# Final-pass down projection and LayerNorm reworked in token halves, with a new second-LayerNorm output path, Pool DMAs split in four, and a larger deferred share of the previous pass

A Trainium2 kernel in raw Bass for eight cores, reviewed for correctness before it was run.

## The reference

~~~python
import math
import jax, jax.numpy as jnp
from jax import lax
import numpy as np
D_MODEL = 1024
BATCH = 4
SEQ = 8192
DEPTH = 1
D_A = D_MODEL
D_B = D_MODEL
CONV_A_WIDTH = 3
CONV_B_WIDTH = 31
D_FF = 4 * D_MODEL
N_GROUPS = 16
LN_EPS = 1e-5
ALPHA = (2.0 * DEPTH) ** 0.25
BETA = (8.0 * DEPTH) ** -0.25
W_IN_COLS = 3 * D_A + 2 * D_B + 2 * D_MODEL
kernel_name = "hybrid_shortconv_conformer_gated_deepnorm"
def layernorm(x, gamma, beta):
    xf = x.astype(jnp.float32)
    mu = jnp.mean(xf, axis=-1, keepdims=True)
    var = jnp.mean(jnp.square(xf - mu), axis=-1, keepdims=True)
    y = (xf - mu) * lax.rsqrt(var + LN_EPS)
    y = y * gamma.astype(jnp.float32) + beta.astype(jnp.float32)
    return y.astype(x.dtype)
def causal_depthwise_conv(x, w):
    k = w.shape[0]
    c = x.shape[-1]
    return lax.conv_general_dilated(
        x, w[:, None, :].astype(x.dtype),
        window_strides=(1,),
        padding=[(k - 1, 0)],
        dimension_numbers=("NWC", "WIO", "NWC"),
        feature_group_count=c,
    )
def setup_inputs(seed: int = 0) -> dict:
    key = jax.random.key(seed)
    ks = jax.random.split(key, 20)
    f32 = jnp.float32
    nrm = lambda k, shape, scale: jax.random.normal(k, shape, f32) * scale
    return {
        "x": jax.random.normal(ks[0], (BATCH, SEQ, D_MODEL), f32),
        "w_in": nrm(ks[1], (D_MODEL, W_IN_COLS), D_MODEL ** -0.5),
        "conv_a_w": nrm(ks[2], (CONV_A_WIDTH, D_A), CONV_A_WIDTH ** -0.5),
        "w_out_a": nrm(ks[3], (D_A, D_MODEL), BETA * D_A ** -0.5),
        "conv_b_w": nrm(ks[4], (CONV_B_WIDTH, D_B), CONV_B_WIDTH ** -0.5),
        "conv_b_bias": nrm(ks[5], (D_B,), 0.02),
        "ln_b_gamma": 1.0 + nrm(ks[6], (D_B,), 0.02),
        "ln_b_beta": nrm(ks[7], (D_B,), 0.02),
        "w_out_b": nrm(ks[8], (D_B, D_MODEL), BETA * D_B ** -0.5),
        "w_o": nrm(ks[9], (D_MODEL, D_MODEL), BETA * D_MODEL ** -0.5),
        "ln1_gamma": 1.0 + nrm(ks[10], (D_MODEL,), 0.02),
        "ln1_beta": nrm(ks[11], (D_MODEL,), 0.02),
        "w_up": nrm(ks[12], (D_MODEL, D_FF), D_MODEL ** -0.5),
        "w_down": nrm(ks[13], (D_FF, D_MODEL), BETA * D_FF ** -0.5),
        "ln2_gamma": 1.0 + nrm(ks[14], (D_MODEL,), 0.02),
        "ln2_beta": nrm(ks[15], (D_MODEL,), 0.02),
    }
def token_mixer(x, w_in, conv_a_w, w_out_a, conv_b_w, conv_b_bias,
                ln_b_gamma, ln_b_beta, w_out_b, w_o):
    p = jnp.einsum("bsd,dc->bsc", x, w_in)
    splits = np.cumsum([D_A, D_A, D_A, D_B, D_B, D_MODEL])
    b_a, c_a, v_a, val_b, gate_b, g_a, g_b = jnp.split(p, splits, axis=-1)
    y_a = b_a * causal_depthwise_conv(c_a * v_a, conv_a_w)
    y_a = jnp.einsum("bsc,cd->bsd", y_a, w_out_a)
    u = val_b * jax.nn.sigmoid(gate_b)
    u = causal_depthwise_conv(u, conv_b_w) + conv_b_bias.astype(u.dtype)
    u = jax.nn.silu(layernorm(u, ln_b_gamma, ln_b_beta))
    y_b = jnp.einsum("bsc,cd->bsd", u, w_out_b)
    merged = jax.nn.sigmoid(g_a) * y_a + jax.nn.sigmoid(g_b) * y_b
    return jnp.einsum("bsd,de->bse", merged, w_o)
def channel_mixer(x, w_up, w_down):
    h = jnp.square(jax.nn.relu(jnp.einsum("bsd,df->bsf", x, w_up)))
    return jnp.einsum("bsf,fd->bsd", h, w_down)
def reference(x, w_in, conv_a_w, w_out_a, conv_b_w, conv_b_bias, ln_b_gamma,
              ln_b_beta, w_out_b, w_o, ln1_gamma, ln1_beta, w_up, w_down,
              ln2_gamma, ln2_beta):
    alpha = jnp.asarray(ALPHA, dtype=x.dtype)
    for _ in range(DEPTH):
        mix = token_mixer(x, w_in, conv_a_w, w_out_a, conv_b_w, conv_b_bias,
                          ln_b_gamma, ln_b_beta, w_out_b, w_o)
        x = layernorm(alpha * x + mix, ln1_gamma, ln1_beta)
        ff = channel_mixer(x, w_up, w_down)
        x = layernorm(alpha * x + ff, ln2_gamma, ln2_beta)
    return x
~~~

## The kernel before

This version passed the check below.

~~~python
from contextlib import ExitStack
import numpy as np
import concourse.bass as bass
import concourse.mybir as mybir
from concourse.bass_utils import run_bass_kernel_spmd
F32 = mybir.dt.float32
BF16 = mybir.dt.bfloat16
AF = mybir.ActivationFunctionType
ALU = mybir.AluOpType
D = 1024
SEQ = 8192
BATCH = 4
NCORES = 8
TOK = 4096
T = 512
NPASS = TOK // T
HL = 32
KB = 31
KA = 3
KS = 8
RW = T + 4 * KS - 4
NREP = 3
NTT = 3
ALPHA = float(2.0 ** 0.25)
EPS = 1e-5
NS = 4
WPAD = 64
NMAIN = 8
B0, S30, WO0, A0, UP0, DN0 = 0, 4, 12, 14, 20, 28
NBLK = 36
class Sched:
    def __init__(self, nc, stack):
        self.nc = nc
        self.stack = stack
        self.sems = []
        self.streams = {k: [] for k in ("pe", "act", "dve", "pool", "sp")}
        self.eng_sem = {k: self.new_sem("e_" + k) for k in self.streams}
        self.eng_cnt = {k: 0 for k in self.streams}
        self.waited = {k: {} for k in self.streams}
        self.dma_cnt = {}
        self.buf_w = {}
        self.buf_r = {}
    def new_sem(self, name):
        h = self.stack.enter_context(self.nc.semaphore(name))
        self.sems.append(h)
        return len(self.sems) - 1
    def _waits(self, eng, reads, writes):
        deps = {}
        def add(tok):
            k, v = tok
            if eng == "pe" and k == self.eng_sem["pe"]:
                return
            if deps.get(k, 0) < v:
                deps[k] = v
        for b in reads:
            if b in self.buf_w:
                add(self.buf_w[b])
        for b in writes:
            if b in self.buf_w:
                add(self.buf_w[b])
            for tok in self.buf_r.get(b, {}).items():
                add(tok)
        out = []
        wd = self.waited[eng]
        for k, v in deps.items():
            if wd.get(k, 0) < v:
                wd[k] = v
                out.append((k, v))
        return out
    def _commit(self, tok, reads, writes):
        for b in reads:
            d = self.buf_r.setdefault(b, {})
            if d.get(tok[0], 0) < tok[1]:
                d[tok[0]] = tok[1]
        for b in writes:
            self.buf_w[b] = tok
            self.buf_r[b] = {}
    def op(self, eng, fn, reads=(), writes=()):
        waits = self._waits(eng, reads, writes)
        self.eng_cnt[eng] += 1
        tok = (self.eng_sem[eng], self.eng_cnt[eng])
        self.streams[eng].append((waits, fn, (tok[0], 1)))
        self._commit(tok, reads, writes)
    def dma(self, eng, semkey, out, in_, reads=(), writes=()):
        waits = self._waits(eng, reads, writes)
        self.dma_cnt[semkey] = self.dma_cnt.get(semkey, 0) + 16
        tok = (semkey, self.dma_cnt[semkey])
        self.streams[eng].append(
            (waits, (lambda e, o=out, i=in_: e.dma_start(out=o, in_=i)), (semkey, 16)))
        self._commit(tok, reads, writes)
    def dma_batch(self, eng, semkey, pairs, reads=(), writes=()):
        waits = self._waits(eng, reads, writes)
        for out, in_ in pairs:
            self.dma_cnt[semkey] = self.dma_cnt.get(semkey, 0) + 16
            self.streams[eng].append(
                (waits, (lambda e, o=out, i=in_: e.dma_start(out=o, in_=i)), (semkey, 16)))
            waits = []
        self._commit((semkey, self.dma_cnt[semkey]), reads, writes)
    def final_wait(self, eng, toks):
        self.streams[eng].append((list(toks), None, None))
    def emit(self, eng, e):
        for waits, fn, inc in self.streams[eng]:
            for k, v in waits:
                e.wait_ge(self.sems[k], v)
            if fn is None:
                continue
            ins = fn(e)
            if inc is not None:
                ins.then_inc(self.sems[inc[0]], inc[1])
def build_nc():
    nc = bass.Bass("TRN2", target_bir_lowering=False)
    xblk = nc.dram_tensor("xblk", [NPASS, 128, 8, T], F32, kind="ExternalInput").ap()
    xh = nc.dram_tensor("xh", [128, 8, HL], F32, kind="ExternalInput").ap()
    wblk = nc.dram_tensor("wblk", [NBLK, 128, 4096], F32, kind="ExternalInput").ap()
    cwb_d = nc.dram_tensor("cwb", [128, 8, 4 * KS], F32, kind="ExternalInput").ap()
    ident4_d = nc.dram_tensor("ident4", [128, 32], F32, kind="ExternalInput").ap()
    cwa_d = nc.dram_tensor("cwa", [128, 8, KA], F32, kind="ExternalInput").ap()
    pv_d = nc.dram_tensor("pv", [128, 7, 8], F32, kind="ExternalInput").ap()
    u0d = nc.dram_tensor("u0d", [8, 128, HL + TOK], BF16).ap()
    yblk = nc.dram_tensor("yblk", [NPASS, 128, 8, T], F32, kind="ExternalOutput").ap()
    wbf = nc.dram_tensor("wbf", [NBLK, 128, 4096 + WPAD], BF16).ap()[:, :, 0:4096]
    with ExitStack() as st:
        def sb(name, shape, dt):
            return st.enter_context(nc.sbuf_tensor(name, shape, dt))
        xbf = [sb(f"xbf{i}", [128, 8, T], BF16) for i in range(2)]
        xhbf = sb("xhbf", [128, 8, HL], BF16)
        tA = [sb(f"tA{i}", [128, T], F32) for i in range(4)]
        sgt = [sb(f"sgt{i}", [128, T], F32) for i in range(2)]
        cvb = [sb(f"cvb{i}", [128, T + 2], BF16) for i in range(2)]
        cvh = sb("cvh", [128, 8, 2], BF16)
        cwrep = sb("cwrep", [128, 8, 4 * KS, 32], BF16)
        rep = [sb(f"rep{i}", [128, 4, RW], BF16) for i in range(NREP)]
        apre = sb("apre", [128, 8, T], BF16)
        u = sb("u", [128, 8, T], F32)
        sq = [sb(f"sq{i}", [128, T], F32) for i in range(2)]
        sumS = [sb(f"sumS{i}", [128, T], F32) for i in range(2)]
        sumQ = [sb(f"sumQ{i}", [128, T], F32) for i in range(2)]
        sbf = [sb(f"sbf{i}", [128, T], BF16) for i in range(2)]
        mu = [sb(f"mu{i}", [128, T], F32) for i in range(2)]
        rstd = [sb(f"rstd{i}", [128, T], F32) for i in range(2)]
        tt = [sb(f"tt{i}", [128, T], F32) for i in range(NTT)]
        bx = sb("bx", [128, 8, T], BF16)
        res = sb("res", [128, 8, T], F32)
        h = sb("h", [128, 32, T], BF16)
        xft = [sb(f"xft{i}", [128, T], F32) for i in range(4)]
        wsl = [sb(f"wsl{i}", [128, 4096], BF16) for i in range(NS)]
        cwa = sb("cwa_s", [128, 8, KA], F32)
        pv = sb("pv_s", [128, 7, 8], F32)
        ones = sb("ones", [128, 128], BF16)
        ps = [st.enter_context(nc.psum_tensor(f"ps{i}", [128, T], F32)) for i in range(8)]
        ident4 = xft[0][:, 0:32]
        hsm = [xft[1][:, HL * i:HL * i + HL] for i in range(2)]
        u0h = [cvb[1][:, HL * i:HL * i + HL] for i in range(8)]
        ust = [(apre[:, k, :], ("apre", k)) for k in range(8)]
        for k in range(16):
            o = (k % 2) * (T // 2)
            ust.append((res[:, k // 2, o:o + T // 2].bitcast(BF16), ("ust", k)))
        cwb = sq[1][:, 0:8 * 4 * KS].rearrange("p (j k) -> p j k", k=4 * KS)
        S = Sched(nc, st)
        wsem = [S.new_sem(f"w{i}") for i in range(NS)]
        wcsem = [S.new_sem(f"wc{i}") for i in range(NS)]
        castsem = [S.new_sem(f"c{i}") for i in range(NBLK)]
        xbsem = [S.new_sem(f"xb{i}") for i in range(2)]
        xhsem = S.new_sem("xh")
        xfsem = [S.new_sem(f"xf{i}") for i in range(8)]
        osem = [S.new_sem(f"o{i}") for i in range(NTT)]
        csem = [S.new_sem(f"k{i}") for i in range(5)]
        repsem = [S.new_sem(f"rp{i}") for i in range(NREP)]
        udsem = [[S.new_sem(f"ud{p}_{i}") for i in range(8)] for p in range(2)]
        uhsem = [S.new_sem(f"uh{i}") for i in range(8)]
        xasem = S.new_sem("xa")
        wasem = S.new_sem("wa")
        bsem = [S.new_sem(f"b{i}") for i in range(4)]
        LATE = 3
        seq = [A0 + k for k in range(6)]
        for i in range(NPASS):
            seq += [S30 + k for k in range(8)] + [WO0, WO0 + 1]
            if i < NPASS - 1:
                seq += [A0 + k for k in range(6)]
            else:
                seq += [DN0 + k for k in range(8 - LATE, 8)]
            seq += [UP0 + k for k in range(8)]
            seq += [DN0 + k for k in range(8 - LATE if i == NPASS - 2 else 8)]
        wstate = {"next_load": 0, "use": 0}
        occ = []
        seen = {}
        for blk in seq:
            occ.append(seen.get(blk, 0))
            seen[blk] = occ[-1] + 1
        BG = {b: 0 for b in list(range(A0, A0 + 6)) + list(range(S30, S30 + 4))}
        BG.update({UP0 + k: 1 for k in range(3)})
        BG.update({DN0 + k: 2 for k in range(2, 5)})
        STORE = {b: 0 for b in range(S30 + 4, A0)}
        STORE.update({b: 1 for b in range(UP0 + 3, DN0 + 2)})
        STORE.update({DN0 + k: 2 for k in range(5, 8)})
        def convert(*blks):
            for blk in blks:
                S.dma("pool", castsem[blk], wbf[blk], wblk[blk], writes=[("wbf", blk)])
        def w_load(L):
            blk, s = seq[L], L % NS
            if occ[L] < BG[blk] if blk in BG else occ[L] <= STORE[blk]:
                S.dma("pool", wcsem[s], wsl[s][:], wblk[blk], writes=[("wsl", s)])
            else:
                S.dma("sp", wsem[s], wsl[s][:], wbf[blk],
                      reads=[("wbf", blk)], writes=[("wsl", s)])
        def w_next(expect):
            n = wstate["use"]
            assert seq[n] == expect, (n, seq[n], expect)
            wstate["use"] += 1
            lim = min(n + NS - 1, len(seq) - 1)
            while wstate["next_load"] <= lim:
                w_load(wstate["next_load"])
                wstate["next_load"] += 1
            if expect in STORE and occ[n] == STORE[expect]:
                S.dma("sp", castsem[expect], wbf[expect], wsl[n % NS][:],
                      reads=[("wsl", n % NS)],
                      writes=[("wbf", expect)])
            return n % NS
        rot = {}
        def rt(name, n):
            v = rot.get(name, 0)
            rot[name] = (v + 1) % n
            return v
        held = set()
        busy = set()
        bank_state = {"n": 0}
        def nb():
            for _ in range(NMAIN):
                b = bank_state["n"]
                bank_state["n"] = (b + 1) % NMAIN
                if b not in held and b not in busy:
                    busy.add(b)
                    return b
            raise RuntimeError("no free PSUM bank")
        def rel(*bs):
            for b in bs:
                busy.discard(b)
        def mm(bank_ap, pairs, reads, writes, start=True, stop=True):
            def fn(e, pairs=pairs, bank_ap=bank_ap, start=start, stop=stop):
                last = None
                n = len(pairs)
                for idx, (l, r) in enumerate(pairs):
                    last = e.matmul(bank_ap, lhsT=l, rhs=r,
                                    start=(start and idx == 0), stop=(stop and idx == n - 1))
                return last
            S.op("pe", fn, reads=reads, writes=writes)
        def act(out, in_, func, reads, writes, bias=0.0, scale=1.0):
            S.op("act", lambda e: e.activation(out=out, in_=in_, func=func, bias=bias, scale=scale),
                 reads=reads, writes=writes)
        def tten(eng, out, in0, in1, op, reads, writes):
            S.op(eng, lambda e: e.tensor_tensor(out=out, in0=in0, in1=in1, op=op),
                 reads=reads, writes=writes)
        def tsc(eng, out, in0, s1, s2, op0, op1, reads, writes):
            if s2 is None:
                S.op(eng, lambda e: e.tensor_scalar(out=out, in0=in0, scalar1=s1, scalar2=None, op0=op0),
                     reads=reads, writes=writes)
            else:
                S.op(eng, lambda e: e.tensor_scalar(out=out, in0=in0, scalar1=s1, scalar2=s2,
                                                    op0=op0, op1=op1),
                     reads=reads, writes=writes)
        def stt(out, in0, scalar, in1, op0, op1, reads, writes):
            S.op("dve", lambda e: e.scalar_tensor_tensor(out=out, in0=in0, scalar=scalar, in1=in1,
                                                         op0=op0, op1=op1),
                 reads=reads, writes=writes)
        def copy(eng, out, in_, reads, writes):
            S.op(eng, lambda e: e.tensor_copy(out=out, in_=in_), reads=reads, writes=writes)
        def wk(s, kc, q):
            return wsl[s][:, kc * 512 + q * 128: kc * 512 + (q + 1) * 128]
        hB = [h[:, 8 * m:8 * m + 8, :].rearrange("p a n -> p (a n)") for m in range(4)]
        def hk(m):
            return [("h", f) for f in range(8 * m, 8 * m + 8)]
        def wB(j, kc, which):
            o = kc * 512 + ((j % 2) * 2 + which) * 128
            return hB[j // 2][:, o:o + 128]
        def F_gate(i, j, bv, bgk):
            r = rt("sgt", 2)
            act(sgt[r][:], ps[bgk][:, :], AF.Tanh, reads=[("ps", bgk)], writes=[("sgt", r)], scale=0.5)
            ub, uid = ust[rt("ust", 24)]
            stt(ub, sgt[r][:], 1.0, ps[bv][:, :], ALU.add, ALU.mult,
                reads=[("ps", bv), ("sgt", r)], writes=[uid])
            rel(bv, bgk)
            S.dma("sp", udsem[i % 2][j], u0d[j, :, HL + i * T:HL + (i + 1) * T], ub,
                  reads=[uid], writes=[("u0d", i % 2, j)])
        def F_mm(i, j, bv, bgk):
            for which, b in ((0, bv), (1, bgk)):
                mm(ps[b][:, :], [(wB(j, kc, which), xbf[i % 2][:, kc, :]) for kc in range(8)],
                   reads=hk(j // 2) + [("xbf", i % 2)], writes=[("ps", b)])
        def F_halo(j):
            hv, hg = nb(), nb()
            for which, b in ((0, hv), (1, hg)):
                mm(ps[b][:, 0:HL], [(wB(j, kc, which), xhbf[:, kc, :]) for kc in range(8)],
                   reads=hk(j // 2) + ["xhbf"], writes=[("ps", b)])
            rh = rt("hsm", 2)
            act(hsm[rh], ps[hg][:, 0:HL], AF.Tanh, reads=[("ps", hg)], writes=[("hsm", rh)], scale=0.5)
            ru = rt("u0h", 8)
            stt(u0h[ru], hsm[rh], 1.0, ps[hv][:, 0:HL], ALU.add, ALU.mult,
                reads=[("ps", hv), ("hsm", rh)], writes=[("u0h", ru)])
            rel(hv, hg)
            S.dma("sp", uhsem[j], u0d[j, :, 0:HL], u0h[ru], reads=[("u0h", ru), ("cvb", 1)],
                  writes=[("u0dh", j)])
        FO = (2, 3, 4, 5, 6, 7, 0, 1)
        def stage_F(k, each=None):
            i = FO[k]
            js = range(8)
            if k == 0:
                js = range(2, 8)
                bks = [(nb(), nb()) for _ in range(2)]
                for j in range(2):
                    for which, b in enumerate(bks[j]):
                        mm(ps[b][:, :], [(wB(j, kc, which), xbf[i % 2][:, kc, :]) for kc in range(4)],
                           reads=["w0a", "x0a"], writes=[("ps", b)], start=True, stop=False)
                for j in range(2):
                    for which, b in enumerate(bks[j]):
                        mm(ps[b][:, :], [(wB(j, kc, which), xbf[i % 2][:, kc, :]) for kc in range(4, 8)],
                           reads=hk(0) + [("xbf", i % 2)], writes=[("ps", b)], start=False, stop=True)
                    F_gate(i, j, *bks[j])
            for j in js:
                bv, bgk = nb(), nb()
                F_mm(i, j, bv, bgk)
                F_gate(i, j, bv, bgk)
                if i == 0:
                    F_halo(j)
                if each is not None:
                    each(j)
        def spread(i, j):
            r = (8 * i + j) % NREP
            src = u0d[j].rearrange("(g c) n -> c g n", c=32)
            c0 = i * T + 1
            S.dma_batch("sp", repsem[r],
                        [(rep[r][32 * t:32 * t + 32, :, :], src[:, :, c0 + t:c0 + t + RW])
                         for t in range(4)],
                        reads=[("u0d", i % 2, j)] + ([("u0dh", j)] if i == 0 else []),
                        writes=[("rep", r)])
        def add(out, in0, in1, reads, writes):
            tten("dve", out, in0, in1, ALU.add, reads=reads, writes=writes)
        def bf16_sum(src, reads):
            r = rt("sbf", 2)
            add(sbf[r][:], src[0], src[1], reads=reads, writes=[("sbf", r)])
            return r
        class Stats:
            def __init__(self, k):
                self.k = k
                self.first = None
            def take(self, n, val, valid, sqv, sqid, eng="dve"):
                k = self.k
                if n == 0:
                    self.first = (val, valid, sqv, sqid)
                elif n == 1:
                    v0, i0, s0, q0 = self.first
                    tten(eng, sumQ[k][:], s0, sqv, ALU.add, reads=[q0, sqid], writes=[("sumQ", k)])
                    add(sumS[k][:], v0, val, reads=[i0, valid], writes=[("sumS", k)])
                elif n < 7:
                    tten(eng, sumQ[k][:], sumQ[k][:], sqv, ALU.add, reads=[("sumQ", k), sqid],
                         writes=[("sumQ", k)])
                    add(sumS[k][:], sumS[k][:], val, reads=[("sumS", k), valid], writes=[("sumS", k)])
                else:
                    self.rs = bf16_sum((sumS[k][:], val), [("sumS", k), valid])
                    self.rq = bf16_sum((sumQ[k][:], sqv), [("sumQ", k), sqid])
            def finish(self, li):
                bm, be = nb(), nb()
                for r, b in ((self.rs, bm), (self.rq, be)):
                    mm(ps[b][:, :], [(ones[:, :], sbf[r][:])], reads=[("sbf", r), "ones"],
                       writes=[("ps", b)])
                ln_finalize(bm, be, li)
                rel(bm, be)
        def conv(i, j, st_):
            r = (8 * i + j) % NREP
            b = nb()
            def fn(e, r=r, b=b, j=j):
                last = None
                for k in range(KS):
                    for g in range(4):
                        last = e.matmul(ps[b][32 * g:32 * g + 32, :],
                                        lhsT=cwrep[:, j, g * KS + k, :],
                                        rhs=rep[r][:, g, 4 * k:4 * k + T],
                                        start=(k == 0), stop=(k == KS - 1),
                                        tile_position=(0, 32 * g))
                return last
            S.op("pe", fn, reads=[("rep", r), "cwrep"], writes=[("ps", b)])
            act(u[:, j, :], ps[b][:, :], AF.Identity, reads=[("ps", b), "cst"], writes=[("u", j)],
                bias=pv[:, 0, j:j + 1])
            q = rt("sq", 2)
            act(sq[q][:], ps[b][:, :], AF.Square, reads=[("ps", b), "cst"], writes=[("sq", q)],
                bias=pv[:, 0, j:j + 1])
            rel(b)
            if j + NREP < 8:
                spread(i, j + NREP)
            elif i < NPASS - 1:
                spread(i + 1, j + NREP - 8)
            st_.take(j, u[:, j, :], ("u", j), sq[q][:], ("sq", q))
        def ln_finalize(bm, be, li):
            act(mu[li][:], ps[bm][:, :], AF.Copy, reads=[("ps", bm)], writes=[("mu", li)])
            act(rstd[li][:], ps[bm][:, :], AF.Square, reads=[("ps", bm)], writes=[("rstd", li)])
            stt(rstd[li][:], ps[be][:, :], EPS, rstd[li][:], ALU.add, ALU.subtract,
                reads=[("ps", be), ("rstd", li)], writes=[("rstd", li)])
            act(rstd[li][:], rstd[li][:], AF.Ln, reads=[("rstd", li)], writes=[("rstd", li)])
            act(rstd[li][:], rstd[li][:], AF.Exp, reads=[("rstd", li)], writes=[("rstd", li)], scale=-0.5)
        def ln_center(eng, src, srcid, li):
            r = rt("tt", NTT)
            tten(eng, tt[r][:], src, mu[li][:], ALU.subtract,
                 reads=[srcid, ("mu", li)], writes=[("tt", r)])
            tten(eng, tt[r][:], tt[r][:], rstd[li][:], ALU.mult,
                 reads=[("tt", r), ("rstd", li)], writes=[("tt", r)])
            return r
        def lnc_apply(j, eng="pool"):
            r = ln_center(eng, u[:, j, :], ("u", j), 0)
            def fin():
                act(bx[:, j, :], tt[r][:], AF.Silu, reads=[("tt", r), "cst"], writes=[("bx", j)],
                    bias=pv[:, 2, j:j + 1], scale=pv[:, 1, j:j + 1])
            return fin
        def ln1_apply(R, e_, eng="pool", late=False):
            buf, bid = R
            r = ln_center(eng, buf[:, e_, :], (bid, e_), 0)
            def fin():
                act(bx[:, e_, :], tt[r][:], AF.Identity, reads=[("tt", r), "cst"], writes=[("bx", e_)],
                    bias=pv[:, 4, e_:e_ + 1], scale=pv[:, 3, e_:e_ + 1])
                if late:
                    tsc("dve", buf[:, e_, :], tt[r][:], pv[:, 3, e_:e_ + 1], pv[:, 4, e_:e_ + 1],
                        ALU.mult, ALU.add, reads=[("tt", r), "cst"], writes=[(bid, e_)])
                else:
                    act(buf[:, e_, :], tt[r][:], AF.Identity, reads=[("tt", r), "cst"], writes=[(bid, e_)],
                        bias=pv[:, 4, e_:e_ + 1], scale=pv[:, 3, e_:e_ + 1])
            return fin
        def ln2_apply(i, R, e_, eng="pool"):
            buf, bid = R
            r = ln_center(eng, buf[:, e_, :], (bid, e_), 1)
            def fin():
                act(tt[r][:], tt[r][:], AF.Identity, reads=[("tt", r), "cst"], writes=[("tt", r)],
                    bias=pv[:, 6, e_:e_ + 1], scale=pv[:, 5, e_:e_ + 1])
                S.dma("act", osem[r], yblk[i, :, e_, :], tt[r][:],
                      reads=[("tt", r)], writes=[("y", i, e_)])
            return fin
        def ln2_last(i, R):
            buf, bid = R
            eng = ["pool" if e_ % 3 == 2 else "dve" for e_ in range(7)] + ["pool"]
            def sub(e_):
                tten(eng[e_], buf[:, e_, :], buf[:, e_, :], mu[1][:], ALU.subtract,
                     reads=[(bid, e_), ("mu", 1)], writes=[(bid, e_)])
            order = [0, 2, 1, 5, 3, 7, 4, 6]
            for e_ in (0, 2, 1, 5, 3):
                sub(e_)
            for n, e_ in enumerate(order):
                if e_ in (7, 4, 6):
                    sub(e_)
                tten(eng[e_], buf[:, e_, :], buf[:, e_, :], rstd[1][:], ALU.mult,
                     reads=[(bid, e_), ("rstd", 1)], writes=[(bid, e_)])
                act(buf[:, e_, :], buf[:, e_, :], AF.Identity, reads=[(bid, e_), "cst"],
                    writes=[(bid, e_)], bias=pv[:, 6, e_:e_ + 1], scale=pv[:, 5, e_:e_ + 1])
                S.dma("sp", osem[n % NTT], yblk[i, :, e_, :], buf[:, e_, :],
                      reads=[(bid, e_)], writes=[("y", i, e_)])
        ln_fin = []
        def ln_flush(keep=0):
            while len(ln_fin) > keep:
                ln_fin.pop(0)()
        def stage_S1A(i, first, j):
            xb = xbf[i % 2]
            ra = rt("tA", 4)
            rc = rt("cvb", 2)
            c = cvb[rc]
            cid = ("cvb", rc)
            h0 = None
            for w3 in range(3):
                q = 3 * j + w3
                if q % 4 == 0:
                    stage_S1A.s = w_next(A0 + q // 4)
                s = stage_S1A.s
                b = nb()
                mm(ps[b][:, :], [(wk(s, kc, q % 4), xb[:, kc, :]) for kc in range(8)],
                   reads=[("wsl", s), ("xbf", i % 2)], writes=[("ps", b)])
                b2 = None
                if first and w3 < 2:
                    b2 = nb()
                    mm(ps[b2][:, 0:HL], [(wk(s, kc, q % 4), xhbf[:, kc, :]) for kc in range(8)],
                       reads=[("wsl", s), "xhbf"], writes=[("ps", b2)])
                if w3 == 0:
                    act(tA[ra][:], ps[b][:, :], AF.Copy, reads=[("ps", b)], writes=[("tA", ra)])
                    rel(b)
                    if first:
                        h0 = rt("hsm", 2)
                        act(hsm[h0], ps[b2][:, 0:HL], AF.Copy, reads=[("ps", b2)], writes=[("hsm", h0)])
                        rel(b2)
                elif w3 == 1:
                    if first:
                        tten("dve", cvh[:, j, :], ps[b2][:, HL - 2:HL], hsm[h0][:, HL - 2:HL], ALU.mult,
                             reads=[("ps", b2), ("hsm", h0)], writes=[("cvh", j)])
                        rel(b2)
                    copy("dve", c[:, 0:2], cvh[:, j, :], reads=[("cvh", j)], writes=[cid])
                    tten("dve", c[:, 2:2 + T], ps[b][:, :], tA[ra][:], ALU.mult,
                         reads=[("ps", b), ("tA", ra)], writes=[cid])
                    rel(b)
                    copy("dve", cvh[:, j, :], c[:, T:T + 2], reads=[cid], writes=[("cvh", j)])
                else:
                    rk = rt("sgt", 2)
                    kid = ("sgt", rk)
                    tsc("dve", sgt[rk][:], c[:, 0:T], cwa[:, j, 0:1], None, ALU.mult, None,
                        reads=[cid, "cst"], writes=[kid])
                    for k in range(1, KA):
                        stt(sgt[rk][:], c[:, k:k + T], cwa[:, j, k:k + 1], sgt[rk][:], ALU.mult, ALU.add,
                            reads=[cid, kid, "cst"], writes=[kid])
                    tten("dve", apre[:, j, :], ps[b][:, :], sgt[rk][:], ALU.mult,
                         reads=[("ps", b), kid], writes=[("apre", j)])
                    rel(b)
        def stage_S3(i, M, each):
            xb = xbf[i % 2]
            mbuf, mid = M
            for j in range(8):
                s = w_next(S30 + j)
                rr = []
                for half, (rhs_t, rid) in enumerate(((apre, "apre"), (bx, "bx"))):
                    bgte, by = nb(), nb()
                    mm(ps[bgte][:, :], [(wk(s, kc, 2 * half), xb[:, kc, :]) for kc in range(8)],
                       reads=[("wsl", s), ("xbf", i % 2)], writes=[("ps", bgte)])
                    r = rt("tA", 4)
                    rr.append(r)
                    act(tA[r][:], ps[bgte][:, :], AF.Sigmoid, reads=[("ps", bgte)], writes=[("tA", r)])
                    rel(bgte)
                    mm(ps[by][:, :], [(wk(s, kc, 2 * half + 1), rhs_t[:, kc, :]) for kc in range(8)],
                       reads=[("wsl", s)] + [(rid, kc) for kc in range(8)], writes=[("ps", by)])
                    tten("dve", tA[r][:], ps[by][:, :], tA[r][:], ALU.mult,
                         reads=[("ps", by), ("tA", r)], writes=[("tA", r)])
                    rel(by)
                add(mbuf[:, j, :], tA[rr[0]][:], tA[rr[1]][:],
                    reads=[("tA", rr[0]), ("tA", rr[1])], writes=[(mid, j)])
                each(j)
        xap = [apre[:, 4 + 2 * k:6 + 2 * k, :].rearrange("p a n -> p (a n)").bitcast(F32) for k in range(2)]
        xfb = [t[:] for t in xft + sgt] + xap
        xfid = [[("xft", k)] for k in range(4)] + [[("sgt", k)] for k in range(2)]
        xfid += [[("apre", 4), ("apre", 5)], [("apre", 6), ("apre", 7)]]
        def xload(i, e_):
            S.dma("pool" if e_ < 6 else "act", xfsem[e_], xfb[e_], xblk[i, :, e_, :], reads=[],
                  writes=xfid[e_] + ({0: ["ident4"], 1: [("hsm", 0), ("hsm", 1)]}.get(e_, []) if i == 0 else []))
        def stage_mix(i, M, R, st_):
            mbuf, mid = M
            rbuf, rid = R
            s = w_next(WO0)
            pre = {}
            for e_ in range(3):
                pre[e_] = nb()
                mm(ps[pre[e_]][:, :], [(wk(s, kc, e_), mbuf[:, kc, :]) for kc in range(7)],
                   reads=[("wsl", s)] + [(mid, kc) for kc in range(7)], writes=[("ps", pre[e_])],
                   start=True, stop=False)
            prev = None
            for e_ in range(8):
                if e_ == 4:
                    s = w_next(WO0 + 1)
                if e_ in pre:
                    b = pre[e_]
                    mm(ps[b][:, :], [(wk(s, 7, e_ % 4), mbuf[:, 7, :])],
                       reads=[("wsl", s), (mid, 7)], writes=[("ps", b)], start=False, stop=True)
                else:
                    b = nb()
                    mm(ps[b][:, :], [(wk(s, kc, e_ % 4), mbuf[:, kc, :]) for kc in range(8)],
                       reads=[("wsl", s)] + [(mid, kc) for kc in range(8)], writes=[("ps", b)])
                stt(rbuf[:, e_, :], xfb[e_], ALPHA, ps[b][:, :], ALU.mult, ALU.add,
                    reads=xfid[e_] + [("ps", b)],
                    writes=[(rid, e_)] + ([("ust", 2 * e_), ("ust", 2 * e_ + 1)] if i == 0 else []))
                rel(b)
                q = rt("sq", 2)
                act(sq[q][:], rbuf[:, e_, :], AF.Square, reads=[(rid, e_)], writes=[("sq", q)])
                if prev is not None:
                    st_.take(*prev, eng="pool")
                prev = (e_, rbuf[:, e_, :], (rid, e_), sq[q][:], ("sq", q))
            st_.take(*prev)
        def stage_up(each):
            s = w_next(UP0)
            pre = {}
            for f in range(3):
                pre[f] = nb()
                mm(ps[pre[f]][:, :], [(wk(s, kc, f), bx[:, kc, :]) for kc in range(7)],
                   reads=[("wsl", s)] + [("bx", kc) for kc in range(7)], writes=[("ps", pre[f])],
                   start=True, stop=False)
            for f in range(32):
                if f % 4 == 0 and f > 0:
                    s = w_next(UP0 + f // 4)
                if f in pre:
                    b = pre[f]
                    mm(ps[b][:, :], [(wk(s, 7, f % 4), bx[:, 7, :])],
                       reads=[("wsl", s), ("bx", 7)], writes=[("ps", b)], start=False, stop=True)
                else:
                    b = nb()
                    mm(ps[b][:, :], [(wk(s, kc, f % 4), bx[:, kc, :]) for kc in range(8)],
                       reads=[("wsl", s)] + [("bx", kc) for kc in range(8)], writes=[("ps", b)])
                r = rt("tA", 4)
                act(tA[r][:], ps[b][:, :], AF.Relu, reads=[("ps", b)], writes=[("tA", r)])
                rel(b)
                act(h[:, f, :], tA[r][:], AF.Square, reads=[("tA", r)], writes=[("h", f)])
                each(f)
        def down_part(es, R, st_, each=None):
            rbuf, rid = R
            for e_ in es:
                s = w_next(DN0 + e_)
                b = nb()
                dpairs = [(wsl[s][:, kc * 128:(kc + 1) * 128], h[:, kc, :]) for kc in range(32)]
                if e_ == 0:
                    mm(ps[b][:, :], dpairs[:26], reads=[("wsl", s)] + [("h", kc) for kc in range(26)],
                       writes=[("ps", b)], start=True, stop=False)
                    mm(ps[b][:, :], dpairs[26:], reads=[("wsl", s)] + [("h", kc) for kc in range(26, 32)],
                       writes=[("ps", b)], start=False, stop=True)
                else:
                    mm(ps[b][:, :], dpairs, reads=[("wsl", s)] + [("h", kc) for kc in range(32)],
                       writes=[("ps", b)])
                stt(rbuf[:, e_, :], rbuf[:, e_, :], ALPHA, ps[b][:, :], ALU.mult, ALU.add,
                    reads=[(rid, e_), ("ps", b)], writes=[(rid, e_)])
                rel(b)
                q = rt("sq", 2)
                act(sq[q][:], rbuf[:, e_, :], AF.Square, reads=[(rid, e_)], writes=[("sq", q)])
                st_.take(e_, rbuf[:, e_, :], (rid, e_), sq[q][:], ("sq", q))
                if each is not None:
                    each(e_)
        S.dma("sp", csem[4], ident4, ident4_d, writes=["ident4"])
        S.dma("sp", csem[0], cwb, cwb_d, writes=[("sq", 1)])
        S.dma("pool", xasem, xbf[0][:, 0:4, :], xblk[2, :, 0:4, :], writes=["x0a"])
        S.dma("pool", wasem, hB[0][:, 0:2048], wblk[0, :, 0:2048], writes=["w0a"])
        S.dma("pool", xbsem[0], xbf[0][:, 4:8, :], xblk[2, :, 4:8, :], writes=[("xbf", 0)])
        S.dma("pool", bsem[0], hB[0][:, 2048:4096], wblk[0, :, 2048:4096], writes=hk(0))
        for m in range(1, 4):
            S.dma("pool", bsem[m], hB[m], wblk[m], writes=hk(m))
        def x_load(i):
            S.dma("pool", xbsem[i % 2], xbf[i % 2][:], xblk[i], writes=[("xbf", i % 2)])
        x_load(3)
        S.dma("pool", xhsem, xhbf[:], xh, writes=["xhbf"])
        S.dma("sp", csem[1], cwa[:], cwa_d, writes=["cst"])
        S.op("dve", lambda e: e.tensor_scalar(out=cwb, in0=cwb, scalar1=0.5, scalar2=None, op0=ALU.mult),
             reads=[("sq", 1)], writes=[("sq", 1)])
        S.dma("sp", csem[2], pv[:], pv_d, writes=["cst"])
        for j in range(8):
            tten("dve", cwrep[:, j, :, :],
                 xft[0][:, None, 0:32].to_broadcast([128, 4 * KS, 32]),
                 cwb[:, j, :, None].to_broadcast([128, 4 * KS, 32]), ALU.mult,
                 reads=["ident4", ("sq", 1)], writes=["cwrep"])
        S.op("pool", lambda e: e.memset(ones[:], 1.0 / D), writes=["ones"])
        def take(tasks, n):
            for _ in range(n):
                if tasks:
                    ln_flush(1)
                    ln_fin.append(tasks.pop(0)())
        stC = Stats(0)
        stD = Stats(1)
        RES = (res, "res")
        MER = (h, "h")
        convert(A0)
        for k in range(8):
            def f0_each(j, k=k):
                if k == 6:
                    if j in (1, 2, 3):
                        spread(0, j - 1)
                    if j in (5, 7):
                        conv(0, (j - 5) // 2, stC)
                elif k == 7:
                    if j % 2 == 1:
                        conv(0, 2 + j // 2, stC)
            stage_F(k, f0_each)
            if k + 2 < 8:
                x_load(FO[k + 2])
                convert(*((A0 + 1, A0 + 2), (A0 + 3, A0 + 4), (A0 + 5, S30), (S30 + 1,),
                          (S30 + 2,), (S30 + 3,))[k])
            if k == 6:
                for L in range(3):
                    w_load(L)
                wstate["next_load"] = 3
        lnc_tasks = [(lambda j=j: lnc_apply(j)) for j in range(8)]
        for j in range(8):
            stage_S1A(0, True, j)
            if j < 2:
                conv(0, 6 + j, stC)
            elif j == 2:
                stC.finish(0)
            else:
                take(lnc_tasks, 2 if j < 6 else 1)
        ln_flush()
        ln2_tasks = []
        for i in range(NPASS):
            last = i == NPASS - 1
            for e_ in range(6):
                xload(i, e_)
            def s3_each(j, i=i, last=last):
                if not last and j in (1, 3, 5):
                    conv(i + 1, j // 2, stC)
                if not last and i > 0:
                    if j == 0:
                        stD.finish(1)
                    else:
                        take(ln2_tasks, 2 if j == 1 else 1)
                    if j == 7:
                        ln_flush()
                if i in (1, 2) and j in (1, 5):
                    convert((UP0 if i == 1 else DN0 + 2) + j // 5)
            M = (xbf[(i + 1) % 2], "mer") if last else MER
            R = (u, "u") if last else RES
            stage_S3(i, M, s3_each)
            for e_ in (6, 7):
                xload(i, e_)
            if not last:
                assert not ln2_tasks
            stM = stC if last else stD
            stage_mix(i, M, R, stM)
            if not last:
                ln1_tasks = [(lambda e_=e_, R=R: ln1_apply(R, e_)) for e_ in range(8)]
                for j in range(8):
                    stage_S1A(i + 1, False, j)
                    if j == 0:
                        stM.finish(0)
                    else:
                        take(ln1_tasks, 2 if j < 3 else 1)
                    if i in (1, 2) and j == 1:
                        convert((UP0 if i == 1 else DN0 + 2) + 2)
                    if j in (2, 5):
                        conv(i + 1, 3 + j // 4, stC)
                take(ln1_tasks, 8)
                ln_flush()
            else:
                def late_each(e_, stM=stM, R=R):
                    if e_ == 8 - LATE:
                        stM.finish(0)
                        for k in range(8):
                            take([lambda k=k: ln1_apply(R, k, "pool" if k % 3 == 2 else "dve", True)], 1)
                        ln_flush()
                down_part(range(8 - LATE, 8), RES, stD, late_each)
                ln2_tasks = [(lambda e_=e_: ln2_apply(NPASS - 2, RES, e_)) for e_ in range(8)]
            def up_each(f, i=i, last=last):
                if f == 4 and i + 2 < NPASS:
                    x_load(i + 2)
                if not last and f in (8, 16, 24):
                    conv(i + 1, 4 + f // 8, stC)
                if last and f == 1:
                    stD.finish(1)
                if last and f % 4 == 3:
                    take(ln2_tasks, 1)
            stage_up(up_each)
            if last:
                ln_flush()
                down_part(range(8), R, stD)
                stD.finish(1)
                ln2_last(i, R)
            else:
                lnc_tasks = [(lambda j=j: lnc_apply(j)) for j in range(8)]
                def d_each(e_, i=i):
                    if e_ == 0:
                        stC.finish(0)
                    elif i < NPASS:
                        take(lnc_tasks, 2)
                    if e_ == 5:
                        ln_flush()
                if i < NPASS - 2:
                    down_part(range(8), RES, stD, d_each)
                    ln2_tasks = [(lambda e_=e_, i=i: ln2_apply(i, RES, e_)) for e_ in range(8)]
                else:
                    down_part(range(8 - LATE), RES, stD, d_each)
                    assert not lnc_tasks
                ln_flush()
        S.final_wait("act", [(k, S.dma_cnt[k]) for k in osem])
        with nc.Block() as block:
            @block.tensor
            def _(e):
                S.emit("pe", e)
            @block.scalar
            def _(e):
                S.emit("act", e)
            @block.vector
            def _(e):
                S.emit("dve", e)
            @block.gpsimd
            def _(e):
                S.emit("pool", e)
            @block.sync
            def _(e):
                S.emit("sp", e)
    return nc
def _weight_blocks(w_in, w_out_a, w_out_b, w_o, w_up, w_down):
    blocks = np.empty((NBLK, 128, 4096), np.float32)
    def kblock(cols_src):
        return cols_src.reshape(8, 128, 512).transpose(1, 0, 2).reshape(128, 4096)
    cA, cC, cV, cVal, cGate, cGa, cGb = [k * D for k in range(7)]
    oB, oC, oV, oVal, oGate, oGa, oGb = cA, cC, cV, cVal, cGate, cGa, cGb
    def col(off, j):
        return w_in[:, off + j * 128: off + (j + 1) * 128]
    for m in range(4):
        cols = np.concatenate([col(oVal, 2 * m), col(oGate, 2 * m),
                               col(oVal, 2 * m + 1), col(oGate, 2 * m + 1)], axis=1)
        blocks[B0 + m] = kblock(cols)
    for j in range(8):
        cols = np.concatenate([col(oGa, j), w_out_a[:, j * 128:(j + 1) * 128],
                               col(oGb, j), w_out_b[:, j * 128:(j + 1) * 128]], axis=1)
        blocks[S30 + j] = kblock(cols)
    for m in range(2):
        blocks[WO0 + m] = kblock(w_o[:, m * 512:(m + 1) * 512])
    a_cols = []
    for j in range(8):
        a_cols += [col(oC, j), col(oV, j), col(oB, j)]
    for m in range(6):
        blocks[A0 + m] = kblock(np.concatenate(a_cols[4 * m:4 * m + 4], axis=1))
    for m in range(8):
        blocks[UP0 + m] = kblock(w_up[:, m * 512:(m + 1) * 512])
    for e_ in range(8):
        blocks[DN0 + e_] = (w_down[:, e_ * 128:(e_ + 1) * 128]
                            .reshape(32, 128, 128).transpose(1, 0, 2).reshape(128, 4096))
    return blocks
_NC_CACHE = {}
def kernel(x, w_in, conv_a_w, w_out_a, conv_b_w, conv_b_bias, ln_b_gamma, ln_b_beta,
           w_out_b, w_o, ln1_gamma, ln1_beta, w_up, w_down, ln2_gamma, ln2_beta):
    f = lambda a: np.ascontiguousarray(np.asarray(a, dtype=np.float32))
    x = f(x)
    wblk = _weight_blocks(f(w_in), f(w_out_a), f(w_out_b), f(w_o), f(w_up), f(w_down))
    taps = np.zeros((4 * KS, D), np.float32)
    taps[4 * KS - KB:] = f(conv_b_w)
    cwb = np.ascontiguousarray(
        taps.reshape(KS, 4, 8, 4, 32).transpose(1, 4, 2, 3, 0).reshape(128, 8, 4 * KS))
    cwa = np.ascontiguousarray(f(conv_a_w).T.reshape(8, 128, KA).transpose(1, 0, 2))
    vecs = [conv_b_bias, ln_b_gamma, ln_b_beta, ln1_gamma, ln1_beta, ln2_gamma, ln2_beta]
    pv = np.ascontiguousarray(np.stack([f(v).reshape(8, 128).T for v in vecs], axis=1))
    in_maps = []
    for c in range(NCORES):
        b, half = c // 2, c % 2
        t0 = half * TOK
        xs = x[b, t0:t0 + TOK, :]
        xb = np.ascontiguousarray(xs.reshape(NPASS, T, 8, 128).transpose(0, 3, 2, 1))
        if half == 0:
            xh = np.zeros((128, 8, HL), np.float32)
        else:
            xh = np.ascontiguousarray(x[b, t0 - HL:t0, :].reshape(HL, 8, 128).transpose(2, 1, 0))
        in_maps.append({"xblk": xb, "xh": xh, "wblk": wblk, "cwb": cwb, "cwa": cwa, "pv": pv,
                        "ident4": np.tile(np.eye(32, dtype=np.float32), (4, 1))})
    if "nc" not in _NC_CACHE:
        _NC_CACHE["nc"] = build_nc()
    nc = _NC_CACHE["nc"]
    res = run_bass_kernel_spmd(nc, in_maps, core_ids=list(range(NCORES)))
    out = np.empty((BATCH, SEQ, D), np.float32)
    for c in range(NCORES):
        b, half = c // 2, c % 2
        y = np.asarray(res.results[c]["yblk"], dtype=np.float32)
        out[b, half * TOK:(half + 1) * TOK, :] = y.transpose(0, 3, 2, 1).reshape(TOK, D)
    return out
~~~

## The change

The change shortens the tail of the last pass. The final down projection runs as two 256-token halves, so the LayerNorm and output DMAs of the first half overlap the matmuls of the second, at the cost of streaming the eight down-weight blocks twice. The other passes write the second LayerNorm back into the residual buffer and send it out from there, which frees the `tt` slots from the output DMA. Large casting DMAs on the Pool queue become four smaller ones, and four instead of three down blocks of pass 6 are deferred into pass 7.

~~~diff
--- before.py
+++ after.py
@@ -162,17 +162,18 @@
         castsem = [S.new_sem(f"c{i}") for i in range(NBLK)]
         xbsem = [S.new_sem(f"xb{i}") for i in range(2)]
         xhsem = S.new_sem("xh")
         xfsem = [S.new_sem(f"xf{i}") for i in range(8)]
-        osem = [S.new_sem(f"o{i}") for i in range(NTT)]
+        osem = [S.new_sem(f"o{i}") for i in range(8)]
+        lsem = [S.new_sem(f"l{i}") for i in range(8)]
         csem = [S.new_sem(f"k{i}") for i in range(5)]
         repsem = [S.new_sem(f"rp{i}") for i in range(NREP)]
         udsem = [[S.new_sem(f"ud{p}_{i}") for i in range(8)] for p in range(2)]
         uhsem = [S.new_sem(f"uh{i}") for i in range(8)]
         xasem = S.new_sem("xa")
         wasem = S.new_sem("wa")
         bsem = [S.new_sem(f"b{i}") for i in range(4)]
-        LATE = 3
+        LATE = 4
         seq = [A0 + k for k in range(6)]
         for i in range(NPASS):
             seq += [S30 + k for k in range(8)] + [WO0, WO0 + 1]
             if i < NPASS - 1:
@@ -180,8 +181,9 @@
             else:
                 seq += [DN0 + k for k in range(8 - LATE, 8)]
             seq += [UP0 + k for k in range(8)]
             seq += [DN0 + k for k in range(8 - LATE if i == NPASS - 2 else 8)]
+        seq += [DN0 + k for k in range(8)]
         wstate = {"next_load": 0, "use": 0}
         occ = []
         seen = {}
         for blk in seq:
@@ -194,13 +196,15 @@
         STORE.update({b: 1 for b in range(UP0 + 3, DN0 + 2)})
         STORE.update({DN0 + k: 2 for k in range(5, 8)})
         def convert(*blks):
             for blk in blks:
-                S.dma("pool", castsem[blk], wbf[blk], wblk[blk], writes=[("wbf", blk)])
+                S.dma_batch("pool", castsem[blk], quarters(wbf[blk], wblk[blk]), writes=[("wbf", blk)])
+        def quarters(out, in_):
+            return [(out[:, 1024 * k:1024 * k + 1024], in_[:, 1024 * k:1024 * k + 1024]) for k in range(4)]
         def w_load(L):
             blk, s = seq[L], L % NS
             if occ[L] < BG[blk] if blk in BG else occ[L] <= STORE[blk]:
-                S.dma("pool", wcsem[s], wsl[s][:], wblk[blk], writes=[("wsl", s)])
+                S.dma_batch("pool", wcsem[s], quarters(wsl[s][:], wblk[blk]), writes=[("wsl", s)])
             else:
                 S.dma("sp", wsem[s], wsl[s][:], wbf[blk],
                       reads=[("wbf", blk)], writes=[("wsl", s)])
         def w_next(expect):
@@ -424,31 +428,13 @@
         def ln2_apply(i, R, e_, eng="pool"):
             buf, bid = R
             r = ln_center(eng, buf[:, e_, :], (bid, e_), 1)
             def fin():
-                act(tt[r][:], tt[r][:], AF.Identity, reads=[("tt", r), "cst"], writes=[("tt", r)],
+                act(buf[:, e_, :], tt[r][:], AF.Identity, reads=[("tt", r), "cst"], writes=[(bid, e_)],
                     bias=pv[:, 6, e_:e_ + 1], scale=pv[:, 5, e_:e_ + 1])
-                S.dma("act", osem[r], yblk[i, :, e_, :], tt[r][:],
-                      reads=[("tt", r)], writes=[("y", i, e_)])
+                S.dma("act", osem[e_], yblk[i, :, e_, :], buf[:, e_, :],
+                      reads=[(bid, e_)], writes=[("y", i, e_)])
             return fin
-        def ln2_last(i, R):
-            buf, bid = R
-            eng = ["pool" if e_ % 3 == 2 else "dve" for e_ in range(7)] + ["pool"]
-            def sub(e_):
-                tten(eng[e_], buf[:, e_, :], buf[:, e_, :], mu[1][:], ALU.subtract,
-                     reads=[(bid, e_), ("mu", 1)], writes=[(bid, e_)])
-            order = [0, 2, 1, 5, 3, 7, 4, 6]
-            for e_ in (0, 2, 1, 5, 3):
-                sub(e_)
-            for n, e_ in enumerate(order):
-                if e_ in (7, 4, 6):
-                    sub(e_)
-                tten(eng[e_], buf[:, e_, :], buf[:, e_, :], rstd[1][:], ALU.mult,
-                     reads=[(bid, e_), ("rstd", 1)], writes=[(bid, e_)])
-                act(buf[:, e_, :], buf[:, e_, :], AF.Identity, reads=[(bid, e_), "cst"],
-                    writes=[(bid, e_)], bias=pv[:, 6, e_:e_ + 1], scale=pv[:, 5, e_:e_ + 1])
-                S.dma("sp", osem[n % NTT], yblk[i, :, e_, :], buf[:, e_, :],
-                      reads=[(bid, e_)], writes=[("y", i, e_)])
         ln_fin = []
         def ln_flush(keep=0):
             while len(ln_fin) > keep:
                 ln_fin.pop(0)()
@@ -606,8 +592,91 @@
                 act(sq[q][:], rbuf[:, e_, :], AF.Square, reads=[(rid, e_)], writes=[("sq", q)])
                 st_.take(e_, rbuf[:, e_, :], (rid, e_), sq[q][:], ("sq", q))
                 if each is not None:
                     each(e_)
+        def down_halves(i, R):
+            rbuf, rid = R
+            H = T // 2
+            col = (slice(0, H), slice(H, T))
+            m_, r_, k = mu[1], rstd[1], 1
+            def chunk(e_, hf):
+                c = col[hf]
+                uid = ("uh", e_, hf)
+                s = w_next(DN0 + e_)
+                b = nb()
+                mm(ps[b][:, 0:H], [(wsl[s][:, kc * 128:(kc + 1) * 128], h[:, kc, c]) for kc in range(32)],
+                   reads=[("wsl", s)] + [("h", kc) for kc in range(32)], writes=[("ps", b)])
+                stt(rbuf[:, e_, c], rbuf[:, e_, c], ALPHA, ps[b][:, 0:H], ALU.mult, ALU.add,
+                    reads=[(rid, e_), uid, ("ps", b)], writes=[uid])
+                rel(b)
+                q = rt("sq", 2)
+                act(sq[q][:, 0:H], rbuf[:, e_, c], AF.Square, reads=[uid], writes=[("sq", q)])
+                if e_ == 0:
+                    chunk.first = q
+                elif e_ == 1:
+                    add(sumS[k][:, c], rbuf[:, 0, c], rbuf[:, 1, c], reads=[("uh", 0, hf), uid],
+                        writes=[("sumS", k)])
+                    add(sumQ[k][:, c], sq[chunk.first][:, 0:H], sq[q][:, 0:H],
+                        reads=[("sq", chunk.first), ("sq", q)], writes=[("sumQ", k)])
+                elif e_ < 7:
+                    add(sumS[k][:, c], sumS[k][:, c], rbuf[:, e_, c], reads=[("sumS", k), uid],
+                        writes=[("sumS", k)])
+                    add(sumQ[k][:, c], sumQ[k][:, c], sq[q][:, 0:H], reads=[("sumQ", k), ("sq", q)],
+                        writes=[("sumQ", k)])
+                else:
+                    add(sbf[0][:, c], sumS[k][:, c], rbuf[:, e_, c], reads=[("sumS", k), uid],
+                        writes=[("sbf", 0)])
+                    add(sbf[1][:, c], sumQ[k][:, c], sq[q][:, 0:H], reads=[("sumQ", k), ("sq", q)],
+                        writes=[("sbf", 1)])
+            def finish(hf):
+                c = col[hf]
+                bm, be = nb(), nb()
+                for r, b in ((0, bm), (1, be)):
+                    mm(ps[b][:, 0:H], [(ones[:, :], sbf[r][:, c])], reads=[("sbf", r), "ones"],
+                       writes=[("ps", b)])
+                mid, rid_ = ("mu", 1, hf), ("rstd", 1, hf)
+                act(m_[:, c], ps[bm][:, 0:H], AF.Copy, reads=[("ps", bm), ("mu", 1)], writes=[mid])
+                act(r_[:, c], ps[bm][:, 0:H], AF.Square, reads=[("ps", bm), ("rstd", 1)], writes=[rid_])
+                stt(r_[:, c], ps[be][:, 0:H], EPS, r_[:, c], ALU.add, ALU.subtract,
+                    reads=[("ps", be), rid_], writes=[rid_])
+                act(r_[:, c], r_[:, c], AF.Ln, reads=[rid_], writes=[rid_])
+                act(r_[:, c], r_[:, c], AF.Exp, reads=[rid_], writes=[rid_], scale=-0.5)
+                rel(bm, be)
+            def sub(e_, hf, eng):
+                c = col[hf]
+                tten(eng, rbuf[:, e_, c], rbuf[:, e_, c], m_[:, c], ALU.subtract,
+                     reads=[("uh", e_, hf), ("mu", 1, hf)], writes=[("uh", e_, hf)])
+            def scale(e_, hf, eng):
+                c = col[hf]
+                uid = ("uh", e_, hf)
+                tten(eng, rbuf[:, e_, c], rbuf[:, e_, c], r_[:, c], ALU.mult,
+                     reads=[uid, ("rstd", 1, hf)], writes=[uid])
+            def out(e_, hf):
+                c = col[hf]
+                uid = ("uh", e_, hf)
+                act(rbuf[:, e_, c], rbuf[:, e_, c], AF.Identity, reads=[uid, "cst"], writes=[uid],
+                    bias=pv[:, 6, e_:e_ + 1], scale=pv[:, 5, e_:e_ + 1])
+                S.dma("sp", lsem[e_], yblk[i, :, e_, c], rbuf[:, e_, c],
+                      reads=[uid], writes=[("y", i, e_, hf)])
+            for e_ in range(8):
+                chunk(e_, 0)
+            for e_ in range(8):
+                chunk(e_, 1)
+                if e_ == 0:
+                    finish(0)
+                else:
+                    for k_ in ([0, 1] if e_ == 1 else [e_]):
+                        sub(k_, 0, "pool")
+                        scale(k_, 0, "pool")
+                        out(k_, 0)
+            finish(1)
+            for e_ in range(3):
+                sub(e_, 1, "dve")
+            for e_ in range(8):
+                scale(e_, 1, "dve")
+                if e_ + 3 < 8:
+                    sub(e_ + 3, 1, "dve")
+                out(e_, 1)
         S.dma("sp", csem[4], ident4, ident4_d, writes=["ident4"])
         S.dma("sp", csem[0], cwb, cwb_d, writes=[("sq", 1)])
         S.dma("pool", xasem, xbf[0][:, 0:4, :], xblk[2, :, 0:4, :], writes=["x0a"])
         S.dma("pool", wasem, hB[0][:, 0:2048], wblk[0, :, 0:2048], writes=["w0a"])
@@ -615,9 +684,11 @@
         S.dma("pool", bsem[0], hB[0][:, 2048:4096], wblk[0, :, 2048:4096], writes=hk(0))
         for m in range(1, 4):
             S.dma("pool", bsem[m], hB[m], wblk[m], writes=hk(m))
         def x_load(i):
-            S.dma("pool", xbsem[i % 2], xbf[i % 2][:], xblk[i], writes=[("xbf", i % 2)])
+            S.dma_batch("pool", xbsem[i % 2],
+                        [(xbf[i % 2][:, 2 * k:2 * k + 2, :], xblk[i, :, 2 * k:2 * k + 2, :]) for k in range(4)],
+                        writes=[("xbf", i % 2)])
         x_load(3)
         S.dma("pool", xhsem, xhbf[:], xh, writes=["xhbf"])
         S.dma("sp", csem[1], cwa[:], cwa_d, writes=["cst"])
         S.op("dve", lambda e: e.tensor_scalar(out=cwb, in0=cwb, scalar1=0.5, scalar2=None, op0=ALU.mult),
@@ -728,18 +799,16 @@
                     take(ln2_tasks, 1)
             stage_up(up_each)
             if last:
                 ln_flush()
-                down_part(range(8), R, stD)
-                stD.finish(1)
-                ln2_last(i, R)
+                down_halves(i, R)
             else:
                 lnc_tasks = [(lambda j=j: lnc_apply(j)) for j in range(8)]
                 def d_each(e_, i=i):
                     if e_ == 0:
                         stC.finish(0)
                     elif i < NPASS:
-                        take(lnc_tasks, 2)
+                        take(lnc_tasks, 3 if i == NPASS - 2 else 2)
                     if e_ == 5:
                         ln_flush()
                 if i < NPASS - 2:
                     down_part(range(8), RES, stD, d_each)
@@ -747,9 +816,9 @@
                 else:
                     down_part(range(8 - LATE), RES, stD, d_each)
                     assert not lnc_tasks
                 ln_flush()
-        S.final_wait("act", [(k, S.dma_cnt[k]) for k in osem])
+        S.final_wait("act", [(k, S.dma_cnt[k]) for k in osem + lsem])
         with nc.Block() as block:
             @block.tensor
             def _(e):
                 S.emit("pe", e)
~~~

## The check

The check is the build for the chip, then a run in the instruction-level simulator with its race detector on. The run must end, and the outputs must be finite and agree with the reference within bounds. The ways it can end:

A. it passes
B. a data race: two accesses to the same memory (SBUF, PSUM or DRAM) that nothing orders, a PSUM bank conflict among them
C. a semaphore race: a wait that different increments can meet, or an increment or clear that is not ordered with a wait and can change what the wait sees
D. deadlock or hang: instructions wait on each other for ever, whether the build finds the cycle, the simulator stops, or the run times out
E. NaN or inf turns up in an output or on the way
F. wrong values: finite, but they differ from the reference by more than the check allows
G. a read of memory that was never written or still holds another tile's data, or an access out of bounds
H. the build refuses the kernel: no space, an operand or instruction that the hardware rules do not allow, or a check of the builder such as low-precision accumulation
I. the chip stops the program with an error

## The review, before the run

**`mu[1]` and `rstd[1]` in `down_halves.finish` (least trusted).** The half writes use new ids `("mu", 1, hf)` and `("rstd", 1, hf)` and list `("mu", 1)` and `("rstd", 1)` only as reads. The scheduler therefore adds no wait for earlier readers of these tiles. Those readers are the Pool subtract and multiply of `ln2_apply` for pass 6, issued during `stage_up`.
- Each of those tasks ends with an ACT op that reads `("tt", r)`, so ACT has waited for the Pool multiply, which follows the Pool subtract.
- `up_each` takes 8 tasks (f = 3, 7, …, 31), and `ln_flush()` runs before `down_halves`. All eight ACT ops therefore precede the ACT writes of `m_` and `r_`.
- The DVE `stt` on `r_` waits for ACT through `rid_`. The order is indirect but complete.

**`u` under half ids.** The `stt` in `chunk` reads `(rid, e_)` and writes only `("uh", e_, hf)`. The last writer of `("u", e_)` is the late DVE `tsc`, which already waited for its readers, and nothing reads it between that write and `chunk`. Square, the `sumS` adds, `sub`, `scale`, `out` and the DMA all carry the half id. Columns 0:256 and 256:512 do not overlap.

**`sq`, `sumS`, `sumQ`, `sbf`.** `chunk.first` stays valid because chunk 1 takes the other `sq` slot and chunk 2 waits for the DVE read. `finish(0)` uses no `sq`. The halves share whole-tile ids for sums and `sbf`, which only adds waits. The second half's `sbf` write waits for PE's read in `finish(0)`.

**PSUM.** Each half product is 256 fp32 columns in one bank, opened with start, and only 0:H is read. `bm` is read by ACT alone and `be` by DVE alone. The `("ps", b)` ids cover whole banks, so PE reuse waits for the reader. At most two banks are busy here.

**Weight sequence.** Pass 6 ends with DN0..3. Pass 7 uses DN4..7, UP0..7, DN0..7 and the appended DN0..7, which matches 4 + 8 + 16 calls of `w_next`. Each DN block reaches occurrence 8, far past the `BG` and `STORE` thresholds, so these loads come from `wbf`. Slot (n+3)%4 is refilled after the matmuls of n−1 are recorded.

**LATE = 4.** `d_each` takes 3 tasks at e_ = 1, 2, 3, room for 9 against 8, so `assert not lnc_tasks` holds. `stD` takes 0..3 in pass 6 and 4..7 in pass 7. The last mix uses `stC`, so `sumS[1]` and `sumQ[1]` survive in between. `h` also survives because the last merge goes to `xbf[0]`.

**`ln2_apply` into `res`.** The ACT write of `(bid, e_)` waits for Pool, DVE and ACT readers. The DMA waits for ACT's own semaphore. The next mix's `stt` waits for `osem[e_]`, so each of these semaphores has one DMA in flight.

**Batched DMAs.** `dma_batch` puts the buffer waits on the first DMA and commits the total, +64. Consumers wait for all four completions, which fits the Trainium skill's DMA page: only the full increment means the data has landed. A `wcsem` or `xbsem` batch starts only after the previous contents' readers finish. `BG` and `STORE` blocks are disjoint, so `castsem` counts do not mix. The quarters tile 4096 columns and the `x_load` slices tile 8 chunks.

**Semaphores and the end.** The count rises from 101 to 114, below 256. `lsem[e_]` gets two DMAs and its only wait is the final one at 32. `osem[e_]` ends at 7 × 16 = 112. Both lists are in `final_wait`.

**Deadlock.** Every wait names an earlier recorded op, and streams keep recording order. The SP output DMAs of half 0 need `finish(0)` and, through the ACT stream, the chunk matmuls recorded before them, whose weight loads are already ahead of them on SP.

**Numerics and space.** The halves keep the same sums and the formula E[x²] + eps − mean². No tile is added. Every half tile is written before it is read.

Chances: A 91%, B 4%, C 1%, D 1%, E 0.5%, F 1.5%, G 0.5%, H 0.4%, I 0.1%.

Forecast: A.

## The result

The version passed the check. It also gave the right result on a Trainium2 chip.

## Which parts matter

Each of these was run through the same check:

- the change without its part at lines 198 to 202 (from `S.dma("pool", castsem[blk], wbf[blk], wblk[blk], writes=[("wbf", blk)]`) of the kernel before: passed the check
- the change without its part at lines 741 to 751 (from `take(lnc_tasks, 2)`) of the kernel before: was refused by the build ("AssertionError:  /   line 893, in kernel: _NC_CACHE["nc"] = build_nc() /   line 818, in build_nc: assert not lnc_tasks")

## Why

**Outcome.** The version passed the check and gave the right result on a Trainium2 chip. What follows reads the orders off the code, except where a run is named.

**`mu[1]` and `rstd[1]` in `down_halves`.** This is the thinnest order in the change. `finish` writes `("mu", 1, hf)` and `("rstd", 1, hf)`, and names `("mu", 1)` and `("rstd", 1)` only as reads. `_waits` collects earlier readers only for ids in `writes`, so no wait on the Pool reads of pass 6 is derived.

The order comes through `tt`. Each `fin` of `ln2_apply` issues an ACT op that reads `("tt", r)`, so ACT waits for the Pool multiply, which itself waited for the subtract. `up_each` takes a task at f = 3, 7, …, 31, which is eight. `take` flushes to one pending entry and then appends, so two are still pending after the eighth. The `ln_flush()` before `down_halves(i, R)` issues both.

All eight ACT ops then precede the half writes in the ACT stream. Without that flush, the last two ACT ops would not be issued, and nothing would hold the first half's writes, those of `finish(0)`, behind the last two tasks' Pool reads (not run).

**Half ids on `u`.** `chunk` reads `(rid, e_)`, last written by the late `tsc`, and writes `("uh", e_, hf)`. Square, sums, `sub`, `scale`, `out` and the DMA all use the half id. The column ranges 0:256 and 256:512 are disjoint. The DVE-to-DVE step is still covered by a wait, its own or an earlier one, because `_waits` exempts only PE from its own semaphore.

**Task count with `LATE = 4`.** Pass 6 now runs four down blocks, so `d_each` takes LayerNorm tasks at e_ = 1, 2, 3. Three per call gives room for nine against eight. Two per call gives six. The run without the part at lines 741 to 751 decides this: the build stopped at `assert not lnc_tasks`. That part also holds the extended `final_wait`; the run ended before the wait could matter, so it says nothing about it.

**Weight order.** The tail of `seq` is DN4..7, UP0..7, DN0..7, and the added `seq += [DN0 + k for k in range(8)]`. This matches the 4 + 8 + 16 calls of `w_next`. Without the added line, `seq[n]` would run past the list during the build (not run).

**Split Pool DMAs.** `dma_batch` puts the buffer waits on the first piece and commits the total, +64. A consumer waits for that total, so partial completions do not release it. The run without the split at lines 198 to 202 also passed, so that part is not needed to pass the check. It does not cover the similar split in `x_load`.

**Output from `res`.** `ln2_apply` now sends from `buf`, with one `osem[e_]` per chunk. The next mix's `stt` writes `(rid, e_)` and so waits for that DMA; after pass 6's output no mix follows, and the final wait covers it. Three semaphores shared over eight in-flight buffers could let one DMA's increments meet another's wait, a hazard the Trainium skill's "DMA: Bandwidth & Descriptors" page describes (not run). `lsem[e_]` does get two DMAs, but its only wait is the final one at 32.

**PSUM.** A half product fills 256 fp32 columns of one bank, and the id `("ps", b)` covers the whole bank. In `finish`, `bm` is read by ACT alone and `be` by DVE alone.

**Not settled.** No run isolates the `mu`/`rstd` order, the half ids or the new `osem` indexing. Nothing shown gives timings.

## On a chip

By the code, the order on `mu[1]` is indirect but carried by semaphore waits and the ACT stream; a Trainium2 run also gave the right result, though the number of chip runs is not shown. That a VectorE read-after-write between two consecutive ops with no semaphore can read stale data on silicon is stated by the Trainium skill's "VectorE: DVE Perf Modes" page, and in the code `_waits` exempts only PE from waiting on itself.

## The review in hindsight

The forecast was right. The deciding step was to treat the new half ids as a gap in the tracker and then look for another order: "Each of those tasks ends with an ACT op that reads `("tt", r)`, so ACT has waited for the Pool multiply". Counting eight takes in `up_each` and pointing to the `ln_flush()` before `down_halves` closed it.

The count "room for 9 against 8" under `LATE = 4` was confirmed from the other side: with the old count of two, the build stopped at the assertion the review names.

The review judged the split DMAs safe through the committed total. The run with the `convert` and `w_load` split removed also passed, which agrees but does not test the count itself. No real flaw shows in its argument. It could have added that two ACT ops are still pending after the last take, which is why the flush carries the order.

## What to carry to other kernels

When a change gives parts of a buffer new ids in a hand-written dependency tracker, list the readers under the old id and find what orders them before the first write under a new id; a read of the old id waits only for its writer. When a split point moves, recount every task list tied to the loop length: here four down blocks, of which only the last three take tasks, failed the build with two tasks each time and passed with three. When one DMA becomes several on one semaphore, check that consumers wait for the whole sum.
